# A change to a kernel

A Trainium2 kernel in raw Bass. Each change is traced through the code before it is run; then its result is given, and at the end why.

## The inputs

From the reference program:

~~~python
D_MODEL = 1024
BATCH = 1
SEQ = 256
DEPTH = 2
CHUNK = 64
Q_BLOCK = 128
EPS = 1e-6
A_HEADS = 4
A_DK = 64
A_DV = 2 * A_DK
B_HEADS = 4
B_DH = 64
IDX_HEADS = 8
IDX_DIM = 32
DSA_TOPK_MAX = 256
C_HEADS = 4
C_Q_LORA = 256
C_KV_LORA = 128
C_NOPE = 32
C_ROPE = 16
C_DV = 64
ROPE_THETA = 10000.0
REL_BUCKETS = 32
REL_MAX_DIST = 128
N_GROUPS = 4
EXPERTS_PER_GROUP = 8
N_EXPERTS = N_GROUPS * EXPERTS_PER_GROUP
TOP_K_IN_GROUP = 2
D_EXPERT = 512
MOE_BLOCK = 256
IN_SPLITS = (A_HEADS * 2 * A_DK, A_HEADS * 2 * A_DK, A_HEADS * A_DV,
             B_HEADS * B_DH, B_HEADS * B_DH, B_HEADS * B_DH,
             IDX_HEADS * IDX_DIM, IDX_DIM, IDX_HEADS,
             C_Q_LORA, C_KV_LORA, C_ROPE)
D_IN = sum(IN_SPLITS)
D_MIX = A_HEADS * A_DV + B_HEADS * B_DH + C_HEADS * C_DV
kernel_name = "hymba_style_diff_dsa_mla_hiermoe"
_drawn_inputs = setup_inputs
def setup_inputs(seed: int = 0) -> dict:
    key = jax.random.key(seed)
    ks = jax.random.split(key, 24)
    f32 = jnp.float32
    def nrm(k, shape, scale):
        return jax.random.normal(k, shape, f32) * scale
    def gain(k, shape):
        return 1.0 + 0.02 * jax.random.normal(k, shape, f32)
    return {
        "x": nrm(ks[0], (BATCH, SEQ, D_MODEL), 1.0),
        "w_in": nrm(ks[1], (DEPTH, D_MODEL, D_IN), D_MODEL ** -0.5),
        "w_out": nrm(ks[2], (DEPTH, D_MIX, D_MODEL), D_MIX ** -0.5),
        "norm_mix": gain(ks[3], (DEPTH, D_MODEL)),
        "norm_ffn": gain(ks[4], (DEPTH, D_MODEL)),
        "rel_bias": nrm(ks[5], (REL_BUCKETS, A_HEADS + B_HEADS), 0.5),
        "lam_q1": nrm(ks[6], (DEPTH, A_DK), 0.1),
        "lam_k1": nrm(ks[7], (DEPTH, A_DK), 0.1),
        "lam_q2": nrm(ks[8], (DEPTH, A_DK), 0.1),
        "lam_k2": nrm(ks[9], (DEPTH, A_DK), 0.1),
        "diff_subln": gain(ks[10], (DEPTH, A_DV)),
        "mla_q_norm": gain(ks[11], (DEPTH, C_Q_LORA)),
        "mla_kv_norm": gain(ks[12], (DEPTH, C_KV_LORA)),
        "w_uq": nrm(ks[13], (DEPTH, C_Q_LORA, C_HEADS * (C_NOPE + C_ROPE)), C_Q_LORA ** -0.5),
        "w_ukv": nrm(ks[14], (DEPTH, C_KV_LORA, C_HEADS * (C_NOPE + C_DV)), C_KV_LORA ** -0.5),
        "w_group": nrm(ks[15], (DEPTH, D_MODEL, N_GROUPS), D_MODEL ** -0.5),
        "b_group": nrm(ks[16], (DEPTH, N_GROUPS), 0.01),
        "w_expert": nrm(ks[17], (DEPTH, D_MODEL, N_EXPERTS), D_MODEL ** -0.5),
        "b_expert": nrm(ks[18], (DEPTH, N_EXPERTS), 0.01),
        "w_gate": nrm(ks[19], (DEPTH, N_EXPERTS, D_MODEL, D_EXPERT), D_MODEL ** -0.5),
        "w_up": nrm(ks[20], (DEPTH, N_EXPERTS, D_MODEL, D_EXPERT), D_MODEL ** -0.5),
        "w_down": nrm(ks[21], (DEPTH, N_EXPERTS, D_EXPERT, D_MODEL), D_EXPERT ** -0.5),
        "norm_final": gain(ks[22], (D_MODEL,)),
    }
def setup_inputs(seed=0):
    import zlib
    import numpy as np
    out = dict(_drawn_inputs(seed))
    spreads = {}
    factors = {'mla_q_norm': 4.51,
     'mla_kv_norm': 3.78,
     'b_group': 4.081,
     'b_expert': 3.679,
     'norm_final': 8.009,
     'lam_q2': 4.663}
    for name, (base, spread) in spreads.items():
        noise = np.random.default_rng([zlib.crc32(name.encode()), seed]).standard_normal(out[name].shape)
        drawn = base * np.exp(spread * noise) if base else spread * noise
        out[name] = __import__('jax').numpy.asarray(drawn.astype(out[name].dtype))
    for name, factor in factors.items():
        out[name] = (out[name] * factor).astype(out[name].dtype)
    return out
~~~

## The kernel

This version passes the check below. Parts that the changes do not touch are left out, as marked.

~~~python
import math
from contextlib import ExitStack
import numpy as np
import concourse.bass as bass
from concourse import mybir
ALU = mybir.AluOpType
ACT = mybir.ActivationFunctionType
AX = mybir.AxisListType
F32 = mybir.dt.float32
BF16 = mybir.dt.bfloat16
U32 = mybir.dt.uint32
I32 = mybir.dt.int32
P = 128
D_MODEL, SEQ, DEPTH, CHUNK = 1024, 256, 2, 64
EPS = 1e-6
A_HEADS, A_DK = 4, 64
A_DV = 2 * A_DK
B_HEADS, B_DH = 4, 64
IDX_HEADS, IDX_DIM = 8, 32
TOPK = min(256, SEQ // 4)
C_HEADS, C_Q_LORA, C_KV_LORA, C_NOPE, C_ROPE, C_DV = 4, 256, 128, 32, 16, 64
# ... lines 22 to 25 left out
TOK = SEQ // P
KD = D_MODEL // P
# ... lines 28 to 41 left out
AQ, AK, AV, BQ, BK, BV, IQ, IK, IW, CQ, CKV, CKR = np.cumsum(
    [0, 512, 512, 512, 256, 256, 256, 256, 32, 8, 256, 128]).tolist()
D_IN = CKR + C_ROPE
WIN_CHUNKS = ((IK, D_IN), (BV, IK), (BQ, BV), (AQ, AK), (AK, AV), (AV, BQ))
R5 = D_IN - IW
C_ID, C_TRI, C_ONE, C_IOTA1, C_IOTA0 = 0, 128, 256, 384, 416
C_COS, C_SIN, C_LAM, C_HALF, C_THR, C_CODE = 448, 480, 512, 516, 532, 539
C_ALL = C_CODE + N_EXPERTS * MORE + 1
LINE = SEQ + P
STEPS = ([("C", p, t) for t in range(2) for p in range(2)]
# ... lines 52 to 58 stand in the diff
    c = np.zeros((P, C_ALL), np.float32)
    c[:, C_ID:C_ID + P] = np.eye(P)
    c[:, C_TRI:C_TRI + P] = np.triu(np.ones((P, P)), 1)
    c[:, C_ONE:C_ONE + P] = 1.0
# ... lines 63 to 81 left out
    half = REL_BUCKETS // 2
# ... lines 83 to 89 left out
def at(layer, per_layer, n):
    return layer * per_layer + n
class Own:
    def __init__(self, eng, sem):
        self.eng, self.sem, self.n = eng, sem, 0
        eng.sem_clear(sem)
    def mark(self, ins):
        ins.then_inc(self.sem, 1)
        self.n += 1
        return self.n
    def after(self, n=None):
        self.eng.wait_ge(self.sem, self.n if n is None else n)
# ... lines 102 to 104 left out
def spread(ap, dim, n):
    pat = [list(x) for x in ap.ap]
    pat.insert(dim, [0, n])
    return bass.AP(ap.tensor, ap.offset, pat)
def trunk(nc, x_d, w_in, w_out, norm_mix, norm_ffn, rel_bias, lam_q1, lam_k1, lam_q2, lam_k2,
          diff_subln, mla_q_norm, mla_kv_norm, w_uq, w_ukv, w_group, b_group, w_expert, b_expert,
          w_gate, w_up, w_down, norm_final, consts_d, onehot_d, flip_d, out_d):
    lines_d = nc.dram_tensor("bias_lines", (8, LINE), F32, kind="Internal")
    ctx = ExitStack()
    with ctx:
        def sb(name, n, dt=F32):
            return ctx.enter_context(nc.sbuf_tensor(name, [P, n], dt))[:, :]
        def sem(name):
            return ctx.enter_context(nc.semaphore(name))
        def psum(name):
            return ctx.enter_context(nc.psum_tensor(name, [P, 2, 512], F32))[:, :, :]
        pj, lg, tr, pv = psum("pj"), psum("lg"), psum("tr"), psum("pv")
        acc = ((pj[:, 0], pj[:, 1]), (lg[:, 0], lg[:, 1]))
        wide_ps = tr.rearrange("p a b -> p (a b)")
        gu_ps = pv[:, 0, 0:HALF]
        h_ps = pv[:, 1, 0:2 * P].rearrange("p (c h s) -> p c h s", c=HALF // P, h=4)
        pgt_ps = pv[:, 1, 2 * P:(2 + TOK) * P]
        ring = sb("ring", SLOTS * SLOT).rearrange("p (s n) -> p s n", s=SLOTS)
# ... lines 128 to 134 stand in the diff
        wuq = sb("wuq", 2 * 192).rearrange("p (k n) -> p k n", k=2)
        wukv = sb("wukv", 384)
        wr = sb("wr", KD * 36).rearrange("p (j n) -> p j n", j=KD)
        br = sb("br", 36)
        subln = sb("subln", 1)
        gsub = sb("gsub", 1)
        ssq, mean, rms = sb("ssq", 16), sb("mean", 16), sb("rms", 16)
        lam_dot, lam_exp, neglam = sb("lam_dot", 2), sb("lam_exp", 2), sb("neglam", 1)
# ... lines 143 to 145 left out
        fac = sb("fac", 2)
# ... lines 147 to 165 left out
        r5 = take(TOK * R5).rearrange("p (t n) -> p t n", t=TOK)
# ... lines 167 to 172 left out
        vC = take(TOK * C_HEADS * C_DV).rearrange("p (t n) -> p t n", t=TOK)
        logit = take(1024).rearrange("p (b n) -> p b n", b=2)
# ... lines 175 to 180 stand in the diff
        xg = take(2 * KD * P).rearrange("p (b j s) -> p b j s", b=2, j=KD)
        h_rows = take(HALF)
        y = take(D_MODEL)
# ... lines 184 to 197 left out
        cnt = take(N_EXPERTS)
        flags = take(N_EXPERTS * MORE)
# ... lines 200 to 205 stand in the diff
        flip = ring[:, 7, 1024:1024 + P]
        slot_full = [sem(f"slot_full{s}") for s in range(SLOTS)]
# ... lines 208 to 215 stand in the diff
        ssq_ready, rms_ready, pads_ready = sem("ssq_ready"), sem("rms_ready"), sem("pads_ready")
        hn_ready, cn_ready, lam_ready, lam_exped = (
            sem("hn_ready"), sem("cn_ready"), sem("lam_ready"), sem("lam_exped"))
        pj_done, pj_read, tr_done, tr_read = sem("pj_done"), sem("pj_read"), sem("tr_done"), sem("tr_read")
        lg_done, lg_read, pv_done, pv_read = sem("lg_done"), sem("lg_read"), sem("pv_done"), sem("pv_read")
        qk_ready, index_used, maxed, exped, mixed_p = (
            sem("qk_ready"), sem("index_used"), sem("maxed"), sem("exped"), sem("mixed_p"))
        mix_ready, wo_done, x_added, x_summed = sem("mix_ready"), sem("wo_done"), sem("x_added"), sem("x_summed")
        xn_ready, xnT_done, xnT_read = sem("xn_ready"), sem("xnT_done"), sem("xnT_read")
        router_done, gmax_ready, gexped, emax_ready, eexped = (
            sem("router_done"), sem("gmax_ready"), sem("gexped"), sem("emax_ready"), sem("eexped"))
        chosen_ready, pos_done, over_ready = sem("chosen_ready"), sem("pos_done"), sem("over_ready")
        pick_ready, pgate_ready, pgt_read = sem("pick_ready"), sem("pgate_ready"), sem("pgt_read")
        wide_done, wide_read = sem("wide_done"), sem("wide_read")
        gu_done, gu_read, h_done, neg_exped, hid_ready = (
            sem("gu_done"), sem("gu_read"), sem("h_done"), sem("neg_exped"), sem("hid_ready"))
        acc_done = sem("acc_done")
        o_pick, o_pgt_read, o_wide, o_wide_read, o_gu, o_gu_read, o_h, o_neg, o_hid, o_comb = (
            sem(f"over_{n}") for n in ("pick", "pgt_read", "wide", "wide_read", "gu", "gu_read", "h",
                                       "neg", "hid", "comb"))
        own_dve, own_over, own_pool = sem("own_dve"), sem("own_over"), sem("own_pool")
        passed = {n: sem(f"passed_{n}") for n in ("sp", "act", "dve", "pe", "pool")}
        zero_ready, out_done = sem("zero_ready"), sem("out_done")
        x_tiled = x_d.rearrange("b (t p) f -> (b t) p f", p=P)
# ... lines 240 to 245 left out
        def chunk(s, n):
            return ring[:, s, 0:KD * n].rearrange("p (j n) -> p j n", j=KD)
        def down_chunk(s):
            return ring[:, s, :].rearrange("p (k n) -> p k n", k=KE)
        def nk(t):
# ... lines 251 to 258 stand in the diff
                (gain_c[:, C_Q_LORA:], bcast_row(mla_kv_norm, l, C_KV_LORA)),
                (wuq, w_uq.rearrange("l (k p) n -> l p k n", k=2)[l]),
                (wukv, w_ukv[l]),
                (lam_in[:, 0, :], bcast_row(lam_q1, l, A_DK)),
                (lam_in[:, 1, :], bcast_row(lam_k1, l, A_DK)),
                (lam_in[:, 2, :], bcast_row(lam_q2, l, A_DK)),
                (lam_in[:, 3, :], bcast_row(lam_k2, l, A_DK)),
                (subln, diff_subln.rearrange("l (p o) -> l p o", o=1)[l]),
                (gain_ffn, bcast_row(norm_ffn, l, D_MODEL)),
                (wr[:, :, 0:N_GROUPS], w_group.rearrange("l (p j) n -> l p j n", j=KD)[l]),
                (wr[:, :, N_GROUPS:], w_expert.rearrange("l (p j) n -> l p j n", j=KD)[l]),
                (br[:, 0:N_GROUPS], bcast_row(b_group, l, N_GROUPS)),
                (br[:, N_GROUPS:], bcast_row(b_expert, l, N_EXPERTS)),
            )
            assert len(loads) == SMALL
            for dst, src in loads:
                eng.dma_start(dst, src).then_inc(small_in, 16)
        block = ctx.enter_context(nc.Block())
        @block.sync
# ... lines 278 to 289 stand in the diff
                    sp.sem_inc(passed["sp"], 1)
                    sp.dma_start(chunk(i, b - a), win_v[l][:, :, a:b]).then_inc(slot_full[i], 16)
# ... lines 292 to 294 left out
                if l < 1:
                    sp.wait_ge(flip_read, 4)
                for i in range(2):
                    sp.wait_ge(slot_free[6 + i], at(l, FILLS, 1))
                    sp.dma_start(chunk(6 + i, 512), wout_v[l][:, :, 512 * i:512 * i + 512]
                                 ).then_inc(slot_full[6 + i], 16)
                for m in range(ROUNDS):
                    for c in range(3 * BODY):
                        s = c % SLOTS
                        e = l * N_EXPERTS + m * BODY + c // 3
                        sp.wait_ge(slot_free[s], l * FILLS + m * 3 + (c // SLOTS + 2))
                        if c % 3 == 2:
# ... lines 307 to 312 stand in the diff
                more = sp.value_load(over_n_i[0:1, 1:2], min_val=0, max_val=MOST_OVER)
                with sp.If(more > 0):
                    with sp.Fori(0, more) as k:
                        i = done + k
                        e = sp.value_load(over_e_i[0:1, bass.ds(k, 1)], min_val=0, max_val=N_EXPERTS - 1)
                        for c, w in enumerate((gate_v, up_v, down_v)):
                            sp.wait_ge(slot_free[c], at(l, FILLS, FILLS + 1))
                            sp.wait_ge(over_free, i + 1)
                            sp.sem_inc(passed["sp"], 1)
                            sp.dma_start(down_chunk(c) if c == 2 else chunk(c, 512), w[l * N_EXPERTS + e]
                                         ).then_inc(over_full[c], 16)
                    sp.wait_ge(over_free, done + more + 1)
# ... lines 325 to 331 stand in the diff
        def _(pool):
            own = Own(pool, own_pool)
            own.mark(nc.gpsimd.memset(zeros, 0.0))
# ... lines 335 to 338 left out
            pool.sem_inc(zero_ready, 1)
            def rms_of(own, base, n, spans):
                pool.wait_ge(ssq_ready, base + n)
                pool.sem_inc(passed["pool"], 1)
# ... lines 343 to 346 left out
                nc.gpsimd.tensor_tensor(rms[:, a:b], mean[:, a:b], con[:, C_HALF:C_HALF + b - a], ALU.pow
                                        ).then_inc(rms_ready, 1)
            pool.wait_ge(consts_in, 16)
            for l in range(DEPTH):
# ... lines 351 to 357 left out
                pool.sem_inc(pads_ready, 1)
                rms_of(own, base, 3, [(2, 4, C_Q_LORA), (4, 6, C_KV_LORA)])
                if l < 1:
                    pool.wait_ge(flip_read, 4)
                    nc.gpsimd.memset(bias[0:64, 0:8, SEQ - CHUNK:], NEG).then_inc(bias_ready, 1)
# ... lines 363 to 370 left out
        def _(act):
            def copy(out, in_, **k):
                return nc.scalar.activation(out, in_, ACT.Copy, **k)
            def square_sums(l):
                for t in range(TOK):
# ... lines 376 to 387 stand in the diff
                    act.wait_ge(pj_done, at(l, PJ_EV, n_pj[0] + 1))
                    n_pj[0] += 1
                    return pj[:, (n_pj[0] - 1) % 2]
                def tr_wait():
# ... lines 392 to 400 stand in the diff
                    src = pj_wait().rearrange("p (h s) -> p h s", h=2)
                    for h in range(2):
                        for m in range(2):
                            ins = copy(zT[64 * h:64 * h + 64, i + m, :], src[64 * m:64 * m + 64, h, :])
                    ins.then_inc(pj_read, 1)
                def exp(s):
                    kind, _, t = STEPS[s]
# ... lines 408 to 415 left out
                def turned(s):
                    kind, _, t = STEPS[s]
                    n = (1 if kind == "A" else 2) * nk(t)
                    src = tr_wait()
                    if s >= 2:
                        act.wait_ge(pv_done, at(l, PV_USES, 3 + s - 1))
                    copy(pT[:, s % 2, 0:n], src[:, 0:n]).then_inc(tr_read, 1)
                def mixT(t):
                    act.wait_ge(lam_ready, at(l, 2, 2))
                    nc.scalar.activation(xT[:, 0:4, t * P:(t + 1) * P], pj_wait().rearrange("p (j s) -> p j s", j=4),
                                         ACT.Copy, scale=gsub).then_inc(pj_read, 1)
                    copy(xT[:, 4:8, t * P:(t + 1) * P],
# ... lines 428 to 445 stand in the diff
                pair(8)
                for u in range(8):
                    t = u // 4
                    src = tr_wait()
                    if u >= 2:
                        act.wait_ge(index_used, at(l, 8, u - 1))
                    nc.scalar.activation(logit[:, u % 2, 0:2 * nk(t)], src[:, 0:2 * nk(t)], ACT.Relu,
                                         scale=(IDX_DIM * IDX_HEADS) ** -0.5).then_inc(tr_read, 1)
                    if l == 0 and u % 2 == 1:
                        act.wait_ge(flip_done, u // 2 + 1)
                        copy(bias[:, u - 1:u + 1, :].rearrange("p h k -> p (h k)"), lg[:, u // 2 % 2]).then_inc(flip_read, 1)
                pair(10)
                for dst in (qcT, kcT):
                    copy(dst, tr_wait().rearrange("p (g s) -> p g s", g=2)).then_inc(tr_read, 1)
                map_pair(0); exp(0); exp(1)
                map_pair(4); turned(0); turned(1); exp(2); exp(3)
                copy(av[:, 0, :], pj_wait()).then_inc(pj_read, 1)
# ... lines 463 to 465 left out
                copy(av[:, 1, :], pj_wait()).then_inc(pj_read, 1)
# ... lines 467 to 471 left out
                for t in range(TOK):
                    for half in range(TOK - t):
                        act.wait_ge(xnT_done, at(l, 4, 2 * t + half + 1))
                        copy(xT[:, 4 * half:4 * half + 4, t * P:(t + 1) * P],
                             (tr, pj)[t][:, half].rearrange("p (j s) -> p j s", j=4)).then_inc(xnT_read, 1)
                    act.wait_ge(gmax_ready, at(l, TOK, t + 1))
                    nc.scalar.activation(gexp[:, 4 * t:4 * t + 4], glog[:, t, 0:4], ACT.Exp,
# ... lines 479 to 487 stand in the diff
                for m in range(ROUNDS):
                    r = l * ROUNDS + m
                    def wide(n, *dst):
                        for half in range(2):
                            act.wait_ge(wide_done, at(r, WIDE, n + half))
                            copy(dst[half], tr[:, half]).then_inc(wide_read, 1)
# ... lines 494 to 496 left out
                    def products_out(e):
                        act.wait_ge(gu_done, at(r, BODY, e + 1))
                        copy(h_rows, gu_ps).then_inc(gu_read, 1)
# ... lines 500 to 515 left out
                act.sem_inc(passed["act"], 1)
                done = act.value_load(over_n_i[0:1, 0:1], min_val=0, max_val=MOST_OVER * DEPTH)
                more = act.value_load(over_n_i[0:1, 1:2], min_val=0, max_val=MOST_OVER)
                with act.If(more > 0):
                    with act.Fori(0, more) as k:
# ... lines 521 to 525 left out
                        copy(h_rows, gu_ps).then_inc(o_gu_read, 1)
                        act.wait_ge(o_h, i + 1)
                        neg_exp(0).then_inc(o_neg, 1)
                        act.wait_ge(o_wide, i * 2 + 2)
# ... lines 530 to 536 stand in the diff
            v = nc.vector
# ... lines 538 to 574 stand in the diff
                            op0=ALU.mult, op1=ALU.add, accum_out=ssq[:, 2 + 2 * i + t:3 + 2 * i + t]))
                        own.after()
                dve.sem_inc(ssq_ready, 1)
# ... lines 578 to 583 left out
                own.mark(v.tensor_tensor(krope, kr, cos, ALU.mult))
                own.mark(v.tensor_tensor(krot[:, :, 0:8], kr[:, :, 8:16], sin[:, :, 0:8], ALU.mult))
                own.link(v.tensor_tensor(krot[:, :, 8:16], kr[:, :, 0:8], sin[:, :, 8:16], ALU.mult))
# ... lines 587 to 592 stand in the diff
                        o = i * C_Q_LORA
                        ins = v.scalar_tensor_tensor(
                            out=cn[:, t, o:o + n], in0=r5[:, t, a:a + n], scalar=rms[:, 2 + 2 * i + t:3 + 2 * i + t],
                            in1=gain_c[:, o:o + n], op0=ALU.mult, op1=ALU.mult)
                        if i == 0:
# ... lines 598 to 603 stand in the diff
                qrope = prob[:, 0, 0:128].rearrange("p (t h d) -> p t h d", t=TOK, h=C_HEADS)
                qrot = prob[:, 1, 0:128].rearrange("p (t h d) -> p t h d", t=TOK, h=C_HEADS)
# ... lines 606 to 611 left out
                dve.sem_inc(pv_read, 1)
# ... lines 613 to 644 left out
                def front(s):
                    kind, i, t = STEPS[s]
                    n = nk(t)
                    scale = {"A": A_DK, "B": B_DH, "C": C_NOPE + C_ROPE}[kind] ** -0.5
                    add = {"A": lambda: spread(bias[:, i, keys(t)], 1, 2), "C": lambda: spread(bias[:, 8, keys(t)], 1, 2),
# ... lines 650 to 671 left out
                def finish(s):
                    kind, i, t = STEPS[s]
                    dve.wait_ge(pv_done, at(l, PV_USES, 3 + s + 1))
                    src = pv[:, (3 + s) % 2, 0:P]
# ... lines 676 to 680 left out
                    if kind == "A":
                        v.tensor_scalar(dst, src, rden[:, s % 4, 0:1], None, ALU.mult).then_inc(pv_read, 1)
                        dve.wait_ge(pv_read, at(l, PV_USES, 3 + s + 1))
                        col = 6 + 4 * t + i
# ... lines 685 to 724 left out
                def squares(t):
                    v.tensor_tensor_reduce(out=zT_flat[:, t * D_MODEL:(t + 1) * D_MODEL], in0=x[:, t, :], in1=x[:, t, :],
                                           scale=1.0, scalar=0.0, op0=ALU.mult, op1=ALU.add,
                                           accum_out=ssq[:, 14 + t:15 + t]).then_inc(ssq_ready, 1)
# ... lines 729 to 732 left out
                def route(t):
                    dve.wait_ge(router_done, at(l, TOK, t + 1))
                    scale = rms[:, 14 + t:15 + t]
# ... lines 736 to 846 left out
                with dve.If(more > 0):
                    with dve.Fori(0, more) as k:
# ... lines 849 to 859 left out
                        dve.sem_inc(o_pick, 1)
# ... lines 861 to 863 left out
                        dve.sem_inc(passed["dve"], 1)
                dve.nop()
                own = Own(dve, own_dve)
                for t in range(TOK):
                    dve.wait_ge(acc_done, at(l, TOK, t + 1))
                    for half in range(2):
                        own.mark(v.tensor_tensor(part(t, half), acc[t][half], part(t, half), ALU.add))
                    own.after()
                    dve.sem_inc(x_summed, 1)
# ... lines 873 to 887 stand in the diff
                def pj_bank():
                    n = n_pj[0]
                    n_pj[0] += 1
                    if n >= 2:
                        pe.wait_ge(pj_read, at(l, PJ_EV, n - 1))
# ... lines 893 to 899 left out
                def turn_x(t, half):
                    bank = pj_bank()
                    for j in range(4):
                        f = (4 * half + j) * P
                        ins = turn_(bank[:, j * P:(j + 1) * P], rows[:, t, f:f + P], ident)
                    ins.then_inc(pj_done, 1)
                def arrived(i):
                    pe.wait_ge(slot_full[i], l * (16 * FILLS) + 16)
                def columns(out, w):
# ... lines 909 to 917 stand in the diff
                    bank = pj_bank()
                    columns(bank[:, 0:SEQ], chunk(i, 512)[:, :, c:c + P])
                    columns(bank[:, SEQ:2 * SEQ], chunk(i, 512)[:, :, c + P:c + 2 * P]).then_inc(pj_done, 1)
                def used(s):
                    pe.wait_ge(pj_done, at(l, PJ_EV, n_pj[0]))
                    pe.sem_inc(slot_free[s], 1)
# ... lines 924 to 940 left out
                def turn_p(s):
# ... lines 942 to 946 left out
                    bank = tr_bank()
# ... lines 948 to 950 left out
                def values(s):
# ... lines 952 to 955 left out
                    bank = pv[:, (3 + s) % 2]
# ... lines 957 to 960 left out
                    else:
                        vv = bv if kind == "B" else vC
                        for m in range(2):
                            h = i + 2 * m
                            for k in range(t + 1):
# ... lines 966 to 983 stand in the diff
                arrived(1)
                pair(1, IQ - BV)
                bank = pj_bank()
                for t in range(TOK):
                    ins = z_rows(bank[:, 256 * t:256 * t + 256], 1, 512, 0, 256, t)
                ins.then_inc(pj_done, 1)
                used(1)
                for t in range(TOK):
                    pe.wait_ge(cn_ready, at(l, 2, t + 1))
                    bank = tr_bank()
                    for k in range(3):
                        ins = turn_(bank[:, k * P:(k + 1) * P], cn[:, t, k * P:(k + 1) * P], ident)
                    ins.then_inc(tr_done, 1)
# ... lines 997 to 1002 stand in the diff
                                 start=(k == 0), stop=(k == 1))
                ins.then_inc(pv_done, 1)
                for t in range(TOK):
                    if t == 1:
# ... lines 1007 to 1013 stand in the diff
                    for m in range(2):
                        for i in range(2):
                            a = IDX_DIM * (u % 4 + i)
                            ins = mm(banks[i][:, m * nk(t):(m + 1) * nk(t)], zT[a:a + 32, 12 + m, t * P:(t + 1) * P],
                                     zT[a:a + 32, 14, 0:nk(t)], start=True, stop=True, tile_position=(a, 0))
                            if m == 1:
# ... lines 1020 to 1025 stand in the diff
                        for i in range(2):
                            ins = mm(lg[:, u // 2 % 2, SEQ * i:SEQ * i + SEQ], flip, bias[:, u + i, :], start=True, stop=True)
# ... lines 1028 to 1031 left out
                for pad in (qpad, kpad):
                    bank = tr_bank()
# ... lines 1034 to 1044 left out
                turn_p(0); turn_p(1); logits(2)
                arrived(5)
# ... lines 1047 to 1064 stand in the diff
                used(5)
                values(8); values(9); turn_p(10); turn_p(11); values(10); values(11); logits(12)
                def turn_mix(t):
                    pe.wait_ge(mix_ready, at(l, 2, t + 1))
                    if t == 1:
                        pe.wait_ge(x_added, at(l, 4, 2))
                    turn_x(t, 0)
# ... lines 1072 to 1078 stand in the diff
                                 start=(k == 0), stop=(k == KD - 1))
                    if k1 == KD:
# ... lines 1081 to 1090 left out
                def router(t):
# ... lines 1092 to 1094 left out
                    for j in range(KD):
                        ins = mm(pv[:, t, 0:36], xT[:, j, t * P:(t + 1) * P], wr[:, j, :],
                                 start=(j == 0), stop=(j == KD - 1))
                    ins.then_inc(router_done, 1)
# ... lines 1099 to 1105 stand in the diff
                out_half(0, 1, KD // 2)
                turn_mix(1)
# ... lines 1108 to 1113 left out
                for s in (6, 7):
                    pe.sem_inc(slot_free[s], 1)
# ... lines 1116 to 1168 left out
                for m in range(ROUNDS):
# ... lines 1170 to 1202 left out
                    def add(e):
# ... lines 1204 to 1253 left out
SMALL = 14
# ... lines 1255 to 1260 left out
def bcast_row(d, l, n):
    return d[l].unsqueeze(0).to_broadcast([P, n])
# ... lines 1263 to 1279 left out
~~~

## The check

Each version is built for the chip and then run in the instruction-level simulator with its race detector on. The run must end, and the outputs must be finite and agree with the reference within bounds. A version can fail by a data race, a semaphore race, a deadlock, NaN or inf, wrong values, a read of memory that it has not written, or a refusal by the build. The simulator fills memory that was never written with NaN and refuses most reads of bytes that still belong to an earlier tile.

## Change 1, to the kernel above

~~~diff
--- before.py
+++ after.py
@@ -52,7 +52,7 @@
          + [("B", p, t) for t in range(2) for p in range(2)]
          + [("A", h, t) for t in range(2) for h in range(A_HEADS)])
 NS = len(STEPS)
-PJ_EV = 4 + 9 + 4 + 4
+PJ_EV = 9 + 4 + 4
 TR_EV = 2 + 8 + 2 + NS
 RMS = 7
 def layer_constants():
@@ -128,7 +128,8 @@
         x = sb("x", TOK * D_MODEL).rearrange("p (t f) -> p t f", t=TOK)
         rows = sb("rows", TOK * D_MODEL).rearrange("p (t f) -> p t f", t=TOK)
         xT = sb("xT", KD * SEQ).rearrange("p (j s) -> p j s", j=KD)
-        gain_mix, gain_ffn = sb("gain_mix", D_MODEL), sb("gain_ffn", D_MODEL)
+        gain_end, gain_ffn = sb("gain_end", D_MODEL), sb("gain_ffn", D_MODEL)
+        gain_T = sb("gain_T", DEPTH * KD).rearrange("p (l j) -> p l j", l=DEPTH)
         bias = sb("bias", 9 * SEQ).rearrange("p (h k) -> p h k", h=9)
         con = sb("con", C_ALL)
         gain_c = sb("gain_c", C_Q_LORA + C_KV_LORA)
@@ -175,6 +176,7 @@
         prob = take(1024).rearrange("p (b n) -> p b n", b=2)
         pT = take(1024).rearrange("p (b n) -> p b n", b=2)
         score = (take(P), take(2 * P))
+        diag = logit[:, 0, 0:TOK * P].rearrange("p (t s) -> p t s", t=TOK)
         lam_in = pT[:, 0, 0:4 * A_DK].rearrange("p (v d) -> p v d", v=4)
         lam_product = pT[:, 1, 0:A_DK]
         taken[0] = 0
@@ -200,6 +202,9 @@
         codes = take(OVER)
         shifted = take(2)
         ident = con[:, C_ID:C_ID + P]
+        xT_raw = rows.rearrange("p t f -> p (t f)").rearrange("p (j s) -> p j s", j=KD)
+        x_steps = x.rearrange("q t (p j) -> q t j p", j=KD)
+        rms_ps = lg[:, 0, 0:TOK * P]
         onehot = ring[0:REL_BUCKETS, 7, 0:LINE]
         table = ring[0:REL_BUCKETS, 7, LINE:LINE + 8]
         lines = ring[0:8, 7, 512:512 + LINE]
@@ -208,8 +213,11 @@
         slot_free = [sem(f"slot_free{s}") for s in range(SLOTS)]
         over_full = [sem(f"over_full{i}") for i in range(3)]
         over_free = sem("over_free")
-        consts_in, x_in, tables_in, lines_out, bias_in = (
-            sem("consts_in"), sem("x_in"), sem("tables_in"), sem("lines_out"), sem("bias_in"))
+        consts_in, tables_in, flip_in, lines_out, bias_in = (
+            sem("consts_in"), sem("tables_in"), sem("flip_in"), sem("lines_out"), sem("bias_in"))
+        x_in = [sem(f"x_in{t}") for t in range(TOK)]
+        xt_done, xt_read, diag_ready, rms_spread, xs_ready = (
+            sem("xt_done"), sem("xt_read"), sem("diag_ready"), sem("rms_spread"), sem("xs_ready"))
         line_done, line_copied, bias_ready = sem("line_done"), sem("line_copied"), sem("bias_ready")
         flip_done, flip_read = sem("flip_done"), sem("flip_read")
         gain_in, small_in, final_in = sem("gain_in"), sem("small_in"), sem("final_in")
@@ -251,8 +259,6 @@
             return P * (t + 1)
         def keys(t):
             return slice(SEQ - nk(t), SEQ)
-        def load_gain_mix(eng, l):
-            eng.dma_start(gain_mix, bcast_row(norm_mix, l, D_MODEL)).then_inc(gain_in, 16)
         def load_small(eng, l):
             loads = (
                 (gain_c[:, 0:C_Q_LORA], bcast_row(mla_q_norm, l, C_Q_LORA)),
@@ -278,12 +284,9 @@
         def _(sp):
             for s in range(SLOTS):
                 sp.sem_inc(slot_free[s], 1)
-            sp.dma_start(onehot, onehot_d).then_inc(tables_in, 16)
-            sp.dma_start(table, rel_bias).then_inc(tables_in, 16)
-            sp.dma_start(x, x_tiled.rearrange("t p f -> p t f")).then_inc(x_in, 16)
+            sp.dma_start(x[:, 0, :], x_tiled[0]).then_inc(x_in[0], 16)
             sp.dma_start(con, consts_d).then_inc(consts_in, 16)
-            load_gain_mix(sp, 0)
-            sp.dma_start(flip, flip_d).then_inc(tables_in, 16)
+            sp.dma_start(x[:, 1, :], x_tiled[1]).then_inc(x_in[1], 16)
             for l in range(DEPTH):
                 for i, (a, b) in enumerate(WIN_CHUNKS):
                     sp.wait_ge(slot_free[i], at(l, FILLS, 1))
@@ -307,6 +310,8 @@
                             sp.dma_start(down_chunk(s), down_v[e]).then_inc(slot_full[s], 16)
                         else:
                             sp.dma_start(chunk(s, 512), (gate_v, up_v)[c % 3][e]).then_inc(slot_full[s], 16)
+                    if m == 0 and l + 1 < DEPTH:
+                        load_small(sp, l + 1)
                 sp.wait_ge(over_ready, l + 1)
                 sp.sem_inc(passed["sp"], 1)
                 done = sp.value_load(over_n_i[0:1, 0:1], min_val=0, max_val=MOST_OVER * DEPTH)
@@ -325,7 +330,7 @@
                     sp.sem_inc(passed["sp"], 1)
                 sp.nop()
             for t in range(TOK):
-                sp.wait_ge(hn_ready, DEPTH * TOK + t + 1)
+                sp.wait_ge(hn_ready, t + 1)
                 sp.dma_start(out_tiled[t], rows[:, t, :]).then_inc(out_done, 16)
             sp.wait_ge(out_done, 16 * TOK)
         @block.gpsimd
@@ -376,12 +381,18 @@
                     act.wait_ge(x_summed, at(l, TOK, t + 1))
                     nc.scalar.activation(zT_flat[:, t * D_MODEL:(t + 1) * D_MODEL], x[:, t, :],
                                          ACT.Square, accum_out=ssq[:, t:t + 1]).then_inc(ssq_ready, 1)
-            act.wait_ge(line_done, 1)
-            copy(lines, lg[0:8, 0, 0:LINE]).then_inc(line_copied, 1)
-            act.wait_ge(line_copied, 1)
-            act.dma_start(lines_d.ap(), lines).then_inc(lines_out, 16)
-            act.wait_ge(lines_out, 16)
-            act.dma_start(bias[:, 0:8, :], bass.AP(lines_d, 0, [[1, P], [LINE, 8], [1, SEQ]])).then_inc(bias_in, 16)
+            act.dma_start(gain_T, norm_mix.rearrange("l (p j) -> p l j", j=KD)).then_inc(gain_in, 16)
+            act.dma_start(onehot, onehot_d).then_inc(tables_in, 16)
+            act.dma_start(table, rel_bias).then_inc(tables_in, 16)
+            act.dma_start(flip, flip_d).then_inc(flip_in, 16)
+            def store_lines():
+                act.wait_ge(line_done, 1)
+                copy(lines, pv[0:8, 0, 0:LINE]).then_inc(line_copied, 1)
+                act.wait_ge(line_copied, 1)
+                act.dma_start(lines_d.ap(), lines).then_inc(lines_out, 16)
+            def load_bias():
+                act.wait_ge(lines_out, 16)
+                act.dma_start(bias[:, 0:8, :], bass.AP(lines_d, 0, [[1, P], [LINE, 8], [1, SEQ]])).then_inc(bias_in, 16)
             for l in range(DEPTH):
                 n_pj, n_tr = [0], [0]
                 def pj_wait():
@@ -392,9 +403,6 @@
                     act.wait_ge(tr_done, at(l, TR_EV, n_tr[0] + 1))
                     n_tr[0] += 1
                     return tr[:, (n_tr[0] - 1) % 2]
-                def turn(t, half):
-                    copy(xT[:, 4 * half:4 * half + 4, t * P:(t + 1) * P],
-                         pj_wait().rearrange("p (j s) -> p j s", j=4)).then_inc(pj_read, 1)
                 def pair(i):
                     copy(zT[:, i:i + 2, :], pj_wait().rearrange("p (i s) -> p i s", i=2)).then_inc(pj_read, 1)
                 def map_pair(i):
@@ -428,18 +436,21 @@
                          pj_wait().rearrange("p (j s) -> p j s", j=4)).then_inc(pj_read, 1)
                 square_sums(l)
                 for t in range(TOK):
-                    for half in range(2):
-                        turn(t, half)
-                act.wait_ge(lam_ready, at(l, 2, 1))
-                nc.scalar.activation(lam_exp, lam_dot, ACT.Exp).then_inc(lam_exped, 1)
-                for t in range(TOK):
-                    copy(r5[:, t, :], pj_wait()[:, 0:R5]).then_inc(pj_read, 1)
+                    src = pj_wait()[:, 0:R5]
+                    act.wait_ge(rms_ready, l * RMS + t + 1)
+                    copy(r5[:, t, :], src, scale=rms[:, t:t + 1]).then_inc(pj_read, 1)
+                if l == 0:
+                    store_lines()
                 src = pj_wait()
                 for g in range(4):
                     ins = copy(zT[32 * g:32 * g + 32, 14, :], src[0:32, 0:SEQ])
                 ins.then_inc(pj_read, 1)
                 pair(12)
                 copy(bv, pj_wait().rearrange("p (t n) -> p t n", t=TOK)).then_inc(pj_read, 1)
+                if l == 0:
+                    load_bias()
+                act.wait_ge(lam_ready, at(l, 2, 1))
+                nc.scalar.activation(lam_exp, lam_dot, ACT.Exp).then_inc(lam_exped, 1)
                 for t in range(TOK):
                     copy(cT[:, :, t * P:(t + 1) * P], tr_wait()[:, 0:3 * P].rearrange("p (k s) -> p k s", k=3)
                          ).then_inc(tr_read, 1)
@@ -479,9 +490,6 @@
                                          bias=ngmax[:, t:t + 1], accum_out=gsum[:, t:t + 1]).then_inc(gexped, 1)
                     act.wait_ge(emax_ready, at(l, TOK, t + 1))
                     nc.scalar.activation(ge[:, t:t + 1], shifted[:, t:t + 1], ACT.Exp).then_inc(eexped, 1)
-                if l + 1 < DEPTH:
-                    load_gain_mix(act, l + 1)
-                    load_small(act, l + 1)
                 def neg_exp(b):
                     return nc.scalar.activation(e_neg[:, b], h_ps[:, :, 0:2, :].rearrange("p c h s -> p c (h s)"),
                                                 ACT.Exp, scale=-1.0)
@@ -530,7 +538,7 @@
                         copy(y, wide_ps).then_inc(o_wide_read, 1)
                 act.nop()
             nc_final = bass.AP(norm_final.tensor, norm_final.offset, [[0, P], [1, D_MODEL]])
-            act.dma_start(gain_mix, nc_final).then_inc(final_in, 16)
+            act.dma_start(gain_end, nc_final).then_inc(final_in, 16)
             square_sums(DEPTH)
         @block.vector
         def _(dve):
@@ -538,37 +546,31 @@
             own = Own(dve, own_dve)
             own.mark(v.memset(over_n_f, 0.0))
             own.after()
+            for t in range(TOK):
+                dve.wait_ge(x_in[t], 16)
+                dve.sem_inc(x_summed, 1)
             dve.wait_ge(consts_in, 16)
-            dve.wait_ge(x_in, 16)
-            dve.sem_inc(x_summed, TOK)
-            def normalised(t, col, gain, ready, permuted=True):
-                out = rows[:, t, :]
-                if permuted:
-                    out = out.rearrange("q (j p) -> q p j", j=KD)
-                    src, g = (a.rearrange("q (p j) -> q p j", j=KD) for a in (x[:, t, :], gain))
-                else:
-                    src, g = x[:, t, :], gain
-                v.scalar_tensor_tensor(out=out, in0=src, scalar=rms[:, col:col + 1], in1=g,
-                                       op0=ALU.mult, op1=ALU.mult).then_inc(ready, 1)
             for l in range(DEPTH):
                 own = Own(dve, own_dve)
                 rbase = l * RMS
-                dve.wait_ge(gain_in, at(l, 16, 16))
-                for t in range(TOK):
-                    dve.wait_ge(rms_ready, rbase + (t + 1))
-                    normalised(t, t, gain_mix, hn_ready)
-                dve.wait_ge(small_in, at(l, 16 * SMALL, 16 * SMALL))
-                for i in range(2):
-                    own.mark(v.tensor_tensor_reduce(out=lam_product, in0=lam_in[:, 2 * i, :], in1=lam_in[:, 2 * i + 1, :],
-                                                    scale=1.0, scalar=0.0, op0=ALU.mult, op1=ALU.add,
-                                                    accum_out=lam_dot[:, i:i + 1]))
-                    own.after()
-                v.tensor_scalar(fac[:, 0:1], subln, con[:, l + C_LAM + DEPTH:l + C_LAM + DEPTH + 1], None, ALU.mult
-                                ).then_inc(lam_ready, 1)
-                dve.wait_ge(lam_ready, at(l, 2, 1))
-                v.tensor_copy(gsub, fac[:, 0:1]).then_inc(lam_ready, 1)
-                for t in range(TOK):
-                    dve.wait_ge(pj_read, at(l, PJ_EV, 5 + t))
+                dve.wait_ge(gain_in, 16)
+                for t in range(TOK):
+                    for half in range(2):
+                        js = slice(4 * half, 4 * half + 4)
+                        dve.wait_ge(xt_done, at(l, 4, 2 * t + half + 1))
+                        v.tensor_tensor(xT_raw[:, js, t * P:(t + 1) * P],
+                                        (tr, pv)[t][:, half].rearrange("p (j s) -> p j s", j=4),
+                                        spread(gain_T[:, l, js], 2, P), ALU.mult).then_inc(xt_read, 1)
+                for t in range(TOK):
+                    dve.wait_ge(rms_ready, rbase + t + 1)
+                    v.tensor_scalar(diag[:, t], ident, rms[:, t:t + 1], None, ALU.mult).then_inc(diag_ready, 1)
+                for t in range(TOK):
+                    dve.wait_ge(rms_spread, at(l, TOK, t + 1))
+                    dve.wait_ge(xt_read, at(l, 4, 2 * t + 2))
+                    v.tensor_tensor(xT[:, :, t * P:(t + 1) * P], xT_raw[:, :, t * P:(t + 1) * P],
+                                    spread(rms_ps[:, t * P:(t + 1) * P], 1, KD), ALU.mult).then_inc(xs_ready, 1)
+                for t in range(TOK):
+                    dve.wait_ge(pj_read, at(l, PJ_EV, 1 + t))
                     for i, (a, n) in enumerate(((CQ - IW, C_Q_LORA), (CKV - IW, C_KV_LORA))):
                         own.mark(v.tensor_tensor_reduce(
                             out=cn[:, t, 0:n], in0=r5[:, t, a:a + n], in1=r5[:, t, a:a + n], scale=1.0, scalar=0.0,
@@ -587,6 +589,7 @@
                 for t in range(TOK):
                     own.mark(v.tensor_tensor(kpad[:, t, :, C_NOPE:C_NOPE + C_ROPE], spread(krope[:, t, :], 1, C_HEADS),
                                              spread(krot[:, t, :], 1, C_HEADS), ALU.add))
+                dve.wait_ge(small_in, at(l, 16 * SMALL, 16 * SMALL))
                 dve.wait_ge(rms_ready, rbase + 3)
                 for t in range(TOK):
                     for i, (a, n) in enumerate(((CQ - IW, C_Q_LORA), (CKV - IW, C_KV_LORA))):
@@ -598,6 +601,15 @@
                             own.mark(ins)
                         else:
                             ins.then_inc(cn_ready, 1)
+                for i in range(2):
+                    own.mark(v.tensor_tensor_reduce(out=lam_product, in0=lam_in[:, 2 * i, :], in1=lam_in[:, 2 * i + 1, :],
+                                                    scale=1.0, scalar=0.0, op0=ALU.mult, op1=ALU.add,
+                                                    accum_out=lam_dot[:, i:i + 1]))
+                    own.after()
+                v.tensor_scalar(fac[:, 0:1], subln, con[:, l + C_LAM + DEPTH:l + C_LAM + DEPTH + 1], None, ALU.mult
+                                ).then_inc(lam_ready, 1)
+                dve.wait_ge(lam_ready, at(l, 2, 1))
+                v.tensor_copy(gsub, fac[:, 0:1]).then_inc(lam_ready, 1)
                 dve.wait_ge(pv_done, at(l, PV_USES, 1))
                 own.after()
                 qp = pv[:, 0, 0:TOK * 192].rearrange("p (t h d) -> p t h d", t=TOK, h=C_HEADS)
@@ -873,15 +885,12 @@
             dve.wait_ge(final_in, 16)
             for t in range(TOK):
                 dve.wait_ge(rms_ready, DEPTH * RMS + t + 1)
-                normalised(t, t, gain_mix, hn_ready, permuted=False)
+                v.scalar_tensor_tensor(out=rows[:, t, :], in0=x[:, t, :], scalar=rms[:, t:t + 1], in1=gain_end,
+                                       op0=ALU.mult, op1=ALU.mult).then_inc(hn_ready, 1)
         @block.tensor
         def _(pe):
             mm, turn_ = nc.tensor.matmul, nc.tensor.transpose
             pe.sem_inc(over_free, 1)
-            pe.wait_ge(tables_in, 48)
-            mm(lg[0:8, 0, 0:LINE], table, onehot, start=True, stop=True).then_inc(line_done, 1)
-            pe.wait_ge(consts_in, 16)
-            pe.wait_ge(line_copied, 1)
             pe.wait_ge(zero_ready, 1)
             for l in range(DEPTH):
                 n_pj, n_tr = [0], [0]
@@ -909,9 +918,9 @@
                     for j in range(KD):
                         ins = mm(out, w[:, j], xT[:, j, :], start=(j == 0), stop=(j == KD - 1))
                     return ins
-                def z_rows(out, i, n, c, m, t):
+                def z_rows(out, i, n, c, m, t, src=xT):
                     for j in range(KD):
-                        ins = mm(out, xT[:, j, t * P:(t + 1) * P], chunk(i, n)[:, j, c:c + m],
+                        ins = mm(out, src[:, j, t * P:(t + 1) * P], chunk(i, n)[:, j, c:c + m],
                                  start=(j == 0), stop=(j == KD - 1))
                     return ins
                 def pair(i, c):
@@ -966,18 +975,31 @@
                                 ins = mm(bank[:, 64 * m:64 * m + 64], pT[:, s % 2, m * n + k * P:m * n + (k + 1) * P],
                                          vv[:, k, 64 * h:64 * h + 64], start=(k == 0), stop=(k == t))
                     ins.then_inc(pv_done, 1)
-                for _ in range(20):
+                for _ in range(16 if l == 0 else 4):
                     mm(tr[:, 0], zeros[:, 0:P], zeros[:, P:P + 512], start=True, stop=True)
-                for t in range(TOK):
-                    pe.wait_ge(hn_ready, at(l, TOK, t + 1))
+                if l == 0:
+                    pe.wait_ge(consts_in, 16)
+                for t in range(TOK):
+                    pe.wait_ge(x_summed, at(l, TOK, t + 1))
                     for half in range(2):
-                        turn_x(t, half)
+                        for j in range(4):
+                            ins = turn_((tr, pv)[t][:, half, j * P:(j + 1) * P], x_steps[:, t, 4 * half + j], ident)
+                        ins.then_inc(xt_done, 1)
                 n5 = D_IN - IK
                 arrived(0)
                 for t in range(TOK):
                     bank = pj_bank()
-                    pe.wait_ge(pj_read, at(l, PJ_EV, 2 * t + 2))
-                    z_rows(bank[:, 0:R5], 0, n5, IW - IK, R5, t).then_inc(pj_done, 1)
+                    pe.wait_ge(xt_read, at(l, 4, 2 * t + 2))
+                    z_rows(bank[:, 0:R5], 0, n5, IW - IK, R5, t, xT_raw).then_inc(pj_done, 1)
+                    if t == 0:
+                        for u in range(TOK):
+                            pe.wait_ge(diag_ready, at(l, TOK, u + 1))
+                            mm(rms_ps[:, u * P:(u + 1) * P], con[:, C_ONE:C_ONE + P], diag[:, u], start=True, stop=True
+                               ).then_inc(rms_spread, 1)
+                if l == 0:
+                    pe.wait_ge(tables_in, 32)
+                    mm(pv[0:8, 0, 0:LINE], table, onehot, start=True, stop=True).then_inc(line_done, 1)
+                pe.wait_ge(xs_ready, at(l, TOK, TOK))
                 bank = pj_bank()
                 columns(bank[0:IDX_DIM, 0:SEQ], chunk(0, n5)[:, :, 0:IDX_DIM]).then_inc(pj_done, 1)
                 used(0)
@@ -997,6 +1019,8 @@
                 arrived(2)
                 pair(2, 0)
                 pe.wait_ge(tr_read, at(l, TR_EV, 2))
+                if l == 0:
+                    pe.wait_ge(line_copied, 1)
                 for t in range(TOK):
                     for k in range(2):
                         ins = mm(pv[:, 0, 192 * t:192 * t + 192], cT[:, k, t * P:(t + 1) * P], wuq[:, k, :],
@@ -1007,7 +1031,7 @@
                         pe.wait_ge(pv_read, at(l, PV_USES, 1))
                     mm(pv[:, (1 + t) % 2, 0:384], cT[:, 2, t * P:(t + 1) * P], wukv, start=True, stop=True
                        ).then_inc(pv_done, 1)
-                pe.wait_ge(pj_read, at(l, PJ_EV, 8))
+                pe.wait_ge(pj_read, at(l, PJ_EV, 4))
                 for u in range(0, 8, 2):
                     t = u // 4
                     banks = tr_bank(), tr_bank()
@@ -1020,6 +1044,7 @@
                                 ins.then_inc(tr_done, 1)
                     if l == 0:
                         if u == 0:
+                            pe.wait_ge(flip_in, 16)
                             pe.wait_ge(bias_in, 16)
                         if u >= 4:
                             pe.wait_ge(flip_read, u // 2 - 1)
@@ -1047,18 +1072,18 @@
                 bank = pj_bank()
                 z_rows(bank, 5, 512, 0, 512, 0).then_inc(pj_done, 1)
                 values(0); values(1); turn_p(2); turn_p(3)
-                pe.wait_ge(pj_read, at(l, PJ_EV, 11))
+                pe.wait_ge(pj_read, at(l, PJ_EV, 7))
                 logits(4)
                 pair(3, 256)
                 used(3)
                 values(2); values(3); turn_p(4); turn_p(5); logits(6)
                 values(4); values(5); turn_p(6); turn_p(7)
-                pe.wait_ge(pj_read, at(l, PJ_EV, 13))
+                pe.wait_ge(pj_read, at(l, PJ_EV, 9))
                 logits(8); values(6); values(7)
                 pair(4, 256)
                 used(4)
                 turn_p(8); turn_p(9)
-                pe.wait_ge(pj_read, at(l, PJ_EV, 16))
+                pe.wait_ge(pj_read, at(l, PJ_EV, 12))
                 logits(10)
                 bank = pj_bank()
                 z_rows(bank, 5, 512, 0, 512, 1).then_inc(pj_done, 1)
@@ -1072,7 +1097,7 @@
                     turn_x(t, 1)
                 def out_half(t, half, k0=0, k1=KD):
                     if k0 == 0:
-                        pe.wait_ge(pj_read, at(l, PJ_EV, 17 + 2 * t + 2))
+                        pe.wait_ge(pj_read, at(l, PJ_EV, 13 + 2 * t + 2))
                         arrived(6 + half)
                     for k in range(k0, k1):
                         ins = mm(pj[:, half], xT[:, k, t * P:(t + 1) * P], chunk(6 + half, 512)[:, k, :],
@@ -1099,7 +1124,7 @@
                 turn_mix(0)
                 out_half(0, 0)
                 turn_p(12); turn_p(13); logits(14)
-                pe.wait_ge(pj_read, at(l, PJ_EV, 17))
+                pe.wait_ge(pj_read, at(l, PJ_EV, 13))
                 values(12); values(13)
                 out_half(0, 1, 0, KD // 2)
                 turn_p(14); turn_p(15); values(14); values(15)
~~~

### Trace

1. The hunks in order.
- PJ_EV 21 → 17.
- `gain_mix` → `gain_end`; new `gain_T` [128, 2, 8].
- `diag` aliases `logit[:, 0, 0:256]`.
- `xT_raw` views `rows`, `x_steps` views `x`, and `rms_ps` is `lg[:, 0, 0:256]`.
- Semaphores: `flip_in`, two `x_in`, `xt_done`, `xt_read`, `diag_ready`, `rms_spread`, `xs_ready`.
- SP: x in two loads, `load_small(l+1)` after round 0, final wait on `hn_ready` t+1.
- ACT: table loads, `store_lines` from `pv[:, 0]`, `load_bias` later, r5 copy with scale `rms`, lambda exp later.
- DVE: scales transposed x, builds `diag`, writes `xT`; small-input wait and lambda block move later.
- PE: warm-ups 16/4, transposes into tr and pv, raw r5 projection, rms spread, line product, renumbered pj waits.

2. Layout. `x_steps[:, t, j]` takes features 8p+j with step 8, and the transpose puts p on partitions. `gain_T` is `"l (p j) -> p l j"`, so `gain_T[p, l, j]` is the gain of 8p+j. `spread(..., 2, P)` gives [128, 4, 128], matching four 128-column steps of one bank. `xT_raw` has 8·256 = 2048 elements, exactly `rows`. The shapes agree.

3. Does the mathematics hold? r5 uses unscaled x·gain, then ACT applies `rms[:, t:t+1]` per token row. The other projections use `xT`, scaled by a row broadcast over partitions: ones.T @ diag gives rms of token s on every partition. Each `tensor_tensor` has one PSUM input at most, which is legal. ACT waits `rms_ready` l·7+t+1 before its scale read.

4. pj numbering. Four x turns disappear: r5 is events 1 and 2, ik 3, pair(12) 4. The DVE wait becomes 1+t and the index wait 4. Later waits 11, 13, 16, 17 become 7, 9, 12, 13. Mix turns are 14 to 17, and `13 + 2 * t + 2` gives 15 and 17 = PJ_EV. The counts close.

5. PSUM at layer start. Transposes for t=0 fill tr banks 0 and 1, and t=1 fills pv banks 0 and 1, each with one `xt_done`. DVE reads only a finished bank. PE waits `xt_read` 2 then 4 before the two r5 products, so pv bank 0 is free before the line product. ACT copies lines from it, and PE waits `line_copied` before the wuq product. In layer 1, `x_summed` follows the `acc_done` waits; the rms product also follows `diag_ready`, issued by DVE after both accumulator reads. These edges hold.

6. Rows and x. `xT_raw` is read by PE's r5 products and DVE's scaling. Attention outputs reach `rows` only after later `pv_done` waits. Its previous-layer readers precede the `acc_done` path. Each half of x has its own semaphore, and DVE waits both before the two `x_summed` increments; ACT and PE wait those. No unordered access appears.

7. Is there a wait cycle? PE's r5 product 0 needs `xt_read` 2; DVE supplies it from `xt_done`. PE then needs `diag_ready`, hence `rms_ready`, from Pool after ACT's square sums. ACT does those before its pj wait. DVE needs `rms_spread`, which PE gives after the diagonals. ACT in `store_lines` waits for PE, which needs only loads issued earlier and pj work. The moved lambda wait needs DVE work that does not need the later `cT` copies. No cycle is visible.

8. Can `load_small(l+1)` overwrite live weights? In round 0 the last expert load waits `slot_free[7] >= l*FILLS + 4`, with `s = c % SLOTS` and three fills per slot per round. That count needs an expert product finished, after routing used `wr`, `br` and `gain_ffn`. `lam_in` had to survive the expert phase in the old order too. Whether `krope`, `krot` or the pads share its bytes is in omitted lines.

9. Tables. onehot and table give `tables_in` 32, and flip has its own semaphore. `lines` occupies 512:896 of slot 7, flip starts at 1024, onehot and table end at 392. The slot reload waits `flip_read` 4. `load_bias` waits `lines_out`, and PE waits `bias_in`.

10. The new rms product. PE issues for u = 0, 1: `pe.wait_ge(diag_ready, at(l, TOK, u + 1))`, then a write of `rms_ps[:, u * P:(u + 1) * P]` with `rms_spread` +1. Both live in lg bank 0, columns 0:128 and 128:256, on all four quadrants. DVE issues both diagonals first, then `dve.wait_ge(rms_spread, at(l, TOK, t + 1))`. For t=0 in layer 0 that is value 1, met by u=0 alone. DVE may then read columns 0:128 of lg bank 0.

11. What holds PE's u=1 write away from that read? Its only wait is `diag_ready` 2, raised before the DVE read begins. The extra wait `xt_read` 2 is DVE's own earlier work. Nothing makes PE wait for `xs_ready` 1, and nothing makes DVE wait for `rms_spread` 2 before t=0. If both diagonals are ready, the u=1 product starts right behind u=0 while the DVE read is released by u=0. Layer 1 is identical with 3 and 4.

12. Do disjoint columns save it? The Trainium skill, "PSUM — Partial Sum Buffer", says a TensorE write and a VectorE access in one bank and quadrant at once collide even at disjoint columns, and asks for guarding by bank and quadrant. The bytes do not overlap, so a purely byte-wise detector would be silent. The flag clearing by u=1's `start=True` changes bits, not the u=0 data.

13. Remaining places. The first lg bank 0 reuse follows `xs_ready` 2. `diag` is overwritten by ACT's logit copy only after a later `tr_done`. `hn_ready` now counts only final rows, and SP waits 1 and 2. `gain_T` adds 64 bytes; the total cannot be formed.

14. Weighing. Values, counts and waits otherwise close. The one open pair is PE's write of `rms_ps` for u=1 against DVE's read for t=0, in lg bank 0, from the first layer on. It would be a PSUM bank conflict between two unordered engines. The forecast is a data race, with doubt resting on whether the check tracks banks or bytes.

Verdict before the run: it fails with a data race (chance of passing: 43 in 100).

### Result

The version failed with a data race.

~~~text
PsumBankConflict: PSUM bank conflict (core 0): DVE READ(lg) and the earlier PE WRITE(lg) both use PSUM bank 2, partitions 0-31, and nothing orders them: the earlier instruction is PE instruction #42 and engine DVE is only synchronized with PE instructions through #41.
Prior Instruction I-4008 :  PE Matmult wait:S[diag_ready]>=2 out=[dt.float32@lg_set+128:[[1024, 128], [1, 128]]] in=[dt.float32@arena_set+7344:[[10672, 128], [1, 128]], dt.float32@con_set+256:[[764, 128], [1, 128]]] start_tensor_calc=True stop_tensor_calc=True tile_size=(128, 128) tile_position=(0, 0)  update:S[rms_spread]++1
Current Instruction I-1923 : DVE TensorTensor wait:S[xt_read]>=2 out=[dt.float32@xT_set:[[2048, 128], [256, 8], [1, 128]]] in=[dt.float32@rows_set:[[2048, 128], [256, 8], [1, 128]], dt.float32@lg_set:[[1024, 128], [0, 8], [1, 128]]] op=AluOpType.mult  update:S[xs_ready]++1
~~~

## Trying a fix

Steps 10 to 12 found it. PE I-4008, at `lg_set+128`, `diag_ready` 2, is the u=1 spread; DVE I-1923 is the first `xT` scaling. PE #42 is unordered because DVE has synchronized only through #41. The read must wait for both spreads.

~~~diff
--- before.py
+++ after.py
@@ -566,5 +566,5 @@
                     v.tensor_scalar(diag[:, t], ident, rms[:, t:t + 1], None, ALU.mult).then_inc(diag_ready, 1)
                 for t in range(TOK):
-                    dve.wait_ge(rms_spread, at(l, TOK, t + 1))
+                    dve.wait_ge(rms_spread, at(l, TOK, TOK))
                     dve.wait_ge(xt_read, at(l, 4, 2 * t + 2))
                     v.tensor_tensor(xT[:, :, t * P:(t + 1) * P], xT_raw[:, :, t * P:(t + 1) * P],
~~~

Both reads now follow `rms_spread` 2 in layer 0 and 4 in layer 1, so no spread write can overlap a DVE read of the bank. Both diagonals are issued before this wait and PE needs nothing from `xs_ready` to finish the pair, so no cycle appears. No count or space changes. The remaining risk is a later fault that this early stop hid, likely around the moved small loads or the shared arena. Chance of passing: 76 in 100.

The patched version passed the check.

The run confirms that ordering both spreads before the first scaling ends the conflict and that no later fault showed in the check; the patched version was not run on a chip. The patch cures the fault and gives up only the overlap of the u=1 spread with the t=0 scaling. "The read must wait for both spreads" is one cure while both share a bank: `lg` has two, so splitting them would also separate the pair.

## Why change 1 failed

The rule that decides is the bank rule of the Trainium skill's page "PSUM — Partial Sum Buffer": TensorE and VectorE must be kept apart by bank and quadrant, not by bytes. Before the change there was no such pair: `normalised` scaled x by `rms` in SBUF.

A chip can be harmed: that page reports a collision error and wrong read data for TensorE writes against VectorE accesses on one bank and quadrant, whenever the two overlap in time (not run here).

The trace in hindsight. The forecast was right, by the real cause. Steps 10 to 12 decided it. The result settles the doubt in step 14 on "whether the check tracks banks or bytes": it tracks banks.

One step is false in a detail. Step 6 says DVE waits both halves of x "before the two `x_summed` increments"; the loop waits `x_in[t]` and then raises `x_summed` once for each t, so count 1 follows `x_in[0]` alone. Its conclusion, "No unordered access appears", is about rows and x only and stands, because PE and ACT wait `x_summed` t+1 before they read tile t.

Step 6 leaned on left-out lines for the previous layer's readers of `rows`, and step 8 for `lam_in`; the patched version passed the check with both as they were.

To carry over. When one engine fills several column ranges of a PSUM bank and another engine reads each range after its own count, check that the later writes are ordered against the first read by bank and quadrant, not by columns.
